# A change to a kernel

A Trainium2 kernel in Tile. Each change is traced through the code before it is run; then its result is given, and at the end why.

## The inputs

From the reference program:

~~~python
D_MODEL = 4096
BATCH = 1
SEQ = 256
DEPTH = 1
CHUNK = 64
N_LEFT_CHUNKS = 8
BAND = N_LEFT_CHUNKS + 1
A_WIDTH = D_MODEL // 2
A_HEAD_DIM = 128
A_HEADS = A_WIDTH // A_HEAD_DIM
REL_MAX = 128
REL_SIZE = REL_MAX + CHUNK
B_WIDTH = D_MODEL - A_WIDTH
POOL_WINDOWS = (2, 4, 8, 16)
B_GROUPS = len(POOL_WINDOWS)
B_GROUP_DIM = B_WIDTH // B_GROUPS
MIX_WIDTH = A_WIDTH + B_WIDTH
IN_COLS = 4 * A_WIDTH + 2 * B_WIDTH
XA_HEADS = 4
XA_HEAD_DIM = D_MODEL // 16
XA_WIDTH = XA_HEADS * XA_HEAD_DIM
N_MEM = 256
EPS = 1e-6
NEG_INF = -1e30
kernel_name = "hybrid_chunked_attn_multiscale_pool_block"
_drawn_inputs = setup_inputs
def setup_inputs(seed: int = 0) -> dict:
    key = jax.random.key(seed)
    ks = jax.random.split(key, 18)
    f32 = jnp.float32
    def nrm(k, shape, scale):
        return jax.random.normal(k, shape, f32) * scale
    def gain(k, shape):
        return 1.0 + 0.05 * jax.random.normal(k, shape, f32)
    return {
        "x": nrm(ks[0], (BATCH, SEQ, D_MODEL), 1.0),
        "mem": nrm(ks[1], (BATCH, N_MEM, D_MODEL), 1.0),
        "g_mix_pre": gain(ks[2], (DEPTH, D_MODEL)),
        "w_in": nrm(ks[3], (DEPTH, D_MODEL, IN_COLS), D_MODEL ** -0.5),
        "rel_bias": nrm(ks[4], (DEPTH, A_HEADS, REL_SIZE), 0.5),
        "w_pool": nrm(ks[5], (DEPTH, B_GROUPS, B_GROUP_DIM, B_GROUP_DIM), B_GROUP_DIM ** -0.5),
        "pool_scale": gain(ks[6], (DEPTH, B_WIDTH)),
        "w_out": nrm(ks[7], (DEPTH, MIX_WIDTH, D_MODEL), MIX_WIDTH ** -0.5),
        "g_mix_post": gain(ks[8], (DEPTH, D_MODEL)),
        "g_xa_pre": gain(ks[9], (DEPTH, D_MODEL)),
        "g_mem": gain(ks[10], (DEPTH, D_MODEL)),
        "w_xq": nrm(ks[11], (DEPTH, D_MODEL, XA_WIDTH), D_MODEL ** -0.5),
        "w_xk": nrm(ks[12], (DEPTH, D_MODEL, XA_WIDTH), D_MODEL ** -0.5),
        "w_xv": nrm(ks[13], (DEPTH, D_MODEL, XA_WIDTH), D_MODEL ** -0.5),
        "w_xo": nrm(ks[14], (DEPTH, XA_WIDTH, D_MODEL), XA_WIDTH ** -0.5),
        "g_xa_post": gain(ks[15], (DEPTH, D_MODEL)),
    }
def setup_inputs(seed=0):
    import zlib
    import numpy as np
    out = dict(_drawn_inputs(seed))
    spreads = {}
    factors = {}
    for name, (base, spread) in spreads.items():
        noise = np.random.default_rng([zlib.crc32(name.encode()), seed]).standard_normal(out[name].shape)
        drawn = base * np.exp(spread * noise) if base else spread * noise
        out[name] = __import__('jax').numpy.asarray(drawn.astype(out[name].dtype))
    for name, factor in factors.items():
        out[name] = (out[name] * factor).astype(out[name].dtype)
    return out
~~~

## The kernel

This version passes the check below.

~~~python
from contextlib import ExitStack
import numpy as np
import concourse.bass as bass
import concourse.tile as tile
from concourse import mybir
from concourse._compat import with_exitstack
from concourse.masks import make_identity
F32 = mybir.dt.float32
F32R = mybir.dt.float32r
AF = mybir.ActivationFunctionType
OP = mybir.AluOpType
AX = mybir.AxisListType
P = 128
S = 256
D = 4096
KT = D // P
NH = 16
HD = 128
XH = 4
XHD = 256
CHUNK = 64
REL_MAX = 128
EPS = 1e-6
SUB = 1024
WINDOWS = (2, 4, 8, 16)
NEG_INF = -1e30
G_MIX_PRE, G_MIX_POST, G_XA_PRE, G_MEM, G_XA_POST = 0, 32, 64, 96, 128
POOL_SCALE = 160
INV_COUNT = 176
NVEC = INV_COUNT + 4 * 16
XV_REST = 24
XO_HEAD = 6
XV_HEAD = 12
OUT_HEAD = 4
def stream_order():
    def cols(kind, c):
        return [[(kind, c, 8 * s + i) for i in range(8)] for s in range(KT // 8)]
    def strip(kind, g, k):
        return [(kind, g, k), (kind, g, k + 1)]
    subs = []
    for hg in range(4):
        subs += [strip("v", hg, k) for k in range(0, KT, 2)]
        for h in range(4 * hg, 4 * hg + 4):
            for c in (h, 16 + h, 48 + h):
                subs += cols("in", c)
    for g in range(4):
        for c in [64 + 4 * g + j for j in range(4)] + [80 + 4 * g + j for j in range(4)]:
            subs += cols("in", c)
        if g == 3:
            subs += [strip("xv", 0, k) for k in range(0, XV_HEAD, 2)]
        for c in (0, 2):
            subs += [[("pool", g, c + j, i) for j in range(2) for i in range(4)]]
    subs += [strip("xv", 0, k) for k in range(XV_HEAD, KT, 2)]
    for k in range(0, KT, 8):
        subs += [[("out", c, k + i) for i in range(8)] for c in range(OUT_HEAD)]
    for c in range(OUT_HEAD, KT):
        subs += cols("out", c)
    for k in range(0, KT, 2):
        subs += [[("xk", k)], [("xk", k + 1)]]
        if k < XV_REST:
            subs += [strip("xv", 1, k)]
    for c in range(8):
        subs += cols("xq", c)
    subs += [strip("xv", 1, k) for k in range(XV_REST, KT, 2)]
    for k in (0, 4):
        for c in range(0, XO_HEAD, 2):
            subs += [[("xo", c + j, k + i) for j in range(2) for i in range(4)]]
    for c in range(XO_HEAD, KT):
        subs += [[("xo", c, i) for i in range(8)]]
    return subs
@with_exitstack
def block_kernel(ctx: ExitStack, tc: tile.TileContext, x, mem, ws, relb, vecs, out):
    nc = tc.nc
    subs = stream_order()
    n = len(subs)
    LA = 3
    WB = LA + 1
    RAWB = 4
    XB = 3
    MB = 6
    const = ctx.enter_context(tc.tile_pool(name="const", bufs=1))
    big = ctx.enter_context(tc.tile_pool(name="big", bufs=1))
    wpool = ctx.enter_context(tc.tile_pool(name="wpool", bufs=1))
    xin = ctx.enter_context(tc.tile_pool(name="xin", bufs=XB))
    com = ctx.enter_context(tc.tile_pool(name="com", bufs=1))
    psum = ctx.enter_context(tc.tile_pool(name="psum", bufs=1, space=bass.MemoryType.PSUM))
    ctx.enter_context(tc.manual_schedule())
    free_banks = [f"b{j}" for j in range(8)]
    owner = {}
    def bank(name):
        tag = free_banks.pop(0)
        t = psum.tile([P, 512], F32, tag=tag, name=name)
        owner[id(t)] = (tag, t)
        return t
    def done(t):
        free_banks.append(owner.pop(id(t))[0])
    def buf(tag, shape, name, dtype=F32, bufs=1):
        return com.tile(shape, dtype, tag=tag, name=name, bufs=bufs)
    tasks, firsts = {}, {}
    def at(i, f, *a):
        tasks.setdefault(i, []).append((f, a))
    def first_at(i, f, *a):
        firsts.setdefault(i, []).append((f, a))
    def halves(name):
        t = [big.tile([P, 16, 512], F32R, tag=f"A{j}", name=f"{name}{j}") for j in range(2)]
        def part(kt, k=1):
            return t[kt // 16][:, kt % 16:kt % 16 + k, :]
        return part
    def pairs(ap):
        return ap.rearrange("p (a b) -> p a b", b=S)
    raws, Hs, Ls = {}, {}, {}
    def load_sub(s, cuts=1):
        if s < n:
            raws[s] = wpool.tile([P, SUB], F32, tag="raw", name="raw", bufs=RAWB)
            w = SUB // cuts
            for j in range(cuts):
                nc.sync.dma_start(raws[s][:, j * w:j * w + w], ws[s][:, j * w:j * w + w])
    def split_sub(s, cuts=1):
        if s >= n:
            return
        r = raws.pop(s)
        h = wpool.tile([P, SUB], F32R, tag="wh", name="wh", bufs=WB)
        l = wpool.tile([P, SUB], F32R, tag="wl", name="wl", bufs=WB)
        w = SUB // cuts
        for j in range(cuts):
            c = slice(j * w, j * w + w)
            nc.scalar.copy(h[:, c], r[:, c])
            nc.vector.tensor_sub(l[:, c], r[:, c], h[:, c].bitcast(F32))
        Hs[s], Ls[s] = h, l
    def load_x(src, c, store, tag, eng=None):
        store[c] = xin.tile([P, 2, S], F32, tag=tag, name=tag, bufs=XB)
        (eng or nc.sync).dma_start(store[c], src[c])
    def split_act(dst, src, g):
        nc.scalar.activation(dst[:, :S], src, AF.Copy, scale=g)
        nc.vector.scalar_tensor_tensor(dst[:, S:], src, g, dst[:, :S].bitcast(F32), op0=OP.mult, op1=OP.subtract)
    class Rms:
        def __init__(self, name):
            self.name = name
            self.acc = None
        def square(self, src):
            if self.acc is None:
                self.acc = buf("acc", [P, 2, S], f"acc_{self.name}")
                nc.scalar.activation(self.acc, src, AF.Square)
                self.sq = None
            else:
                self.sq = buf("sq", [P, 2, S], "sq", bufs=2)
                nc.scalar.activation(self.sq, src, AF.Square)
        def add(self):
            if self.sq is not None:
                nc.vector.tensor_add(self.acc, self.acc, self.sq)
                self.sq = None
        def sums(self, src=None, first=True, last=True):
            if first:
                self.p = bank("ms")
            src = self.acc if src is None else src
            for t in range(2):
                for j in range(2):
                    nc.tensor.matmul(self.p[:, t:t + 1], src[:, j, t * P:(t + 1) * P], ones[:, 0:1],
                                     start=first and t + j == 0, stop=last and j == 1, skip_group_check=True)
        def root(self):
            v = const.tile([P, 2], F32, name=f"v_{self.name}")
            nc.vector.tensor_scalar(v, self.p[:, 0:2], 1.0 / D, EPS, op0=OP.mult, op1=OP.add)
            done(self.p)
            self.r = const.tile([P, 2], F32, name=f"r_{self.name}")
            nc.gpsimd.tensor_tensor(out=self.r, in0=v, in1=half, op=OP.pow)
            self.dg = buf("dg", [P, 2, P], "dg")
            for t in range(2):
                nc.vector.tensor_scalar(self.dg[:, t, :], ident, self.r[:, t:t + 1], None, op0=OP.mult)
        def spread(self):
            self.q = bank("mr")
            nc.tensor.matmul(self.q[:, :S], ones, self.dg.rearrange("p a b -> p (a b)"), start=True, stop=True)
        def keep(self):
            self.R = buf("R", [P, S], f"R_{self.name}", bufs=2)
            nc.scalar.copy(self.R, self.q[:, :S])
            done(self.q)
        def all_at(self, i):
            at(i, self.sums)
            first_at(i + 1, self.root)
            at(i + 2, self.spread)
            first_at(i + 3, self.keep)
    def mm_cols(acc, H, L, kk, X, first, last):
        w = slice(kk * P, kk * P + P)
        nc.tensor.matmul(acc, H[:, w], X, start=first, stop=last, skip_group_check=True)
        nc.tensor.matmul(acc[:, :S], L[:, w], X[:, :S], start=False, stop=last, skip_group_check=True)
    def mm_strip(accs, H, L, kk, X, first, last):
        w = slice(kk * 512, kk * 512 + 512)
        for t in range(2):
            xh = X[:, t * P:(t + 1) * P]
            xl = X[:, S + t * P:S + (t + 1) * P]
            nc.tensor.matmul(accs[t], xh, H[:, w], start=first, stop=False)
            nc.tensor.matmul(accs[t], xl, H[:, w], start=False, stop=False)
            nc.tensor.matmul(accs[t], xh, L[:, w], start=False, stop=last)
    def mm_xk(accs, H, L, X, first, last):
        for j in range(8):
            o = accs[j // 2][:, (j % 2) * S:(j % 2) * S + S]
            w = slice(j * P, j * P + P)
            nc.tensor.matmul(o, H[:, w], X[:, :S], start=first and j % 2 == 0, stop=False, skip_group_check=True)
            nc.tensor.matmul(o, H[:, w], X[:, S:], start=False, stop=False, skip_group_check=True)
            nc.tensor.matmul(o, L[:, w], X[:, :S], start=False, stop=last, skip_group_check=True)
    def gather(acc, dst):
        t = buf("t1", [P, S], "t1", bufs=2)
        nc.scalar.copy(t, acc[:, S:])
        nc.vector.tensor_add(dst, acc[:, :S], t)
        done(acc)
    accs = {}
    where = {}
    for i, s in enumerate(subs):
        for t in s:
            where.setdefault(t[:-1], {})[t[-1]] = i
    def begin(*key):
        return min(where[key].values())
    def end(*key):
        return max(where[key].values())
    xch = {}
    rx = Rms("x")
    def x_prep(c):
        for j in range(2):
            kt = 2 * c + j
            split_act(xHL(kt)[:, 0, :], xch[c][:, j, :], gv[:, G_MIX_PRE + kt:G_MIX_PRE + kt + 1])
    def x_stat(c):
        rx.square(xch.pop(c))
        rx.add()
    rx.all_at(KT // 2 - LA + 2)
    hd = {}
    def head_v(hg):
        v = buf("v", [P, 2, 512], "v")
        a = accs.pop(("v", hg))
        for t in range(2):
            nc.scalar.activation(v[:, t, :], a[t], AF.Copy, scale=rx.r[:, t:t + 1])
            done(a[t])
        hd["v", hg] = v
    def scaled(key, dst, R):
        s = buf("t2", [P, S], "t2")
        gather(accs.pop(key), s)
        nc.vector.tensor_mul(dst, s, R.R)
    def head_qk(h, j):
        if j == 0:
            hd["qk", h] = buf("m0", [P, 2, S], "qk")
        scaled(("in", 16 * j + h), hd["qk", h][:, j, :], rx)
    def head_bias(h):
        hd["b", h] = buf("m1", [P, 512], "rb")[:, :384]
        nc.sync.dma_start(hd["b", h], relb[h])
    def head_scores(h):
        p = bank("sc")
        qk = hd.pop(("qk", h))
        nc.tensor.matmul(p[:, 0:P], qk[:, 0, 0:P], qk[:, 1, 0:P], start=True, stop=True)
        nc.tensor.matmul(p[:, P:384], qk[:, 0, P:S], qk[:, 1, :], start=True, stop=True)
        hd["s", h] = p
    parts = (slice(0, P), slice(P, 384))
    def head_max(h):
        e, p = buf("m2", [P, 512], "pr")[:, :384], hd.pop(("s", h))
        nc.vector.scalar_tensor_tensor(e, p[:, :384], HD ** -0.5, hd.pop(("b", h)), op0=OP.mult, op1=OP.add)
        done(p)
        st = buf("st", [P, 8], "st", bufs=2)
        for t, c in enumerate(parts):
            nc.vector.reduce_max(st[:, t:t + 1], e[:, c], axis=AX.X)
        nc.vector.tensor_scalar(st[:, 2:4], st[:, 0:2], -1.0, None, op0=OP.mult)
        hd["p", h] = e, st
    def head_exp(h):
        e, st = hd["p", h]
        for t, c in enumerate(parts):
            nc.scalar.activation(e[:, c], e[:, c], AF.Exp, bias=st[:, 2 + t:3 + t], accum_out=st[:, 4 + t:5 + t])
    def head_soft(h):
        e, st = hd.pop(("p", h))
        nc.vector.reciprocal(st[:, 6:8], st[:, 4:6])
        for t, c in enumerate(parts):
            nc.vector.tensor_scalar(e[:, c], e[:, c], st[:, 6 + t:7 + t], None, op0=OP.mult)
        hd["p", h] = e
    def head_turn(h):
        p, e = bank("pt"), hd.pop(("p", h))
        for j in range(3):
            nc.tensor.transpose(p[:, j * P:(j + 1) * P], e[:, j * P:(j + 1) * P], ident)
        hd["pt", h] = p
    def head_turned(h):
        t, p = buf("m3", [P, 512], "ptc")[:, :384], hd.pop(("pt", h))
        nc.scalar.copy(t, p[:, :384])
        done(p)
        hd["pt", h] = t
    def head_att(h):
        p, v, t = bank("at"), hd["v", h // 4], hd.pop(("pt", h))
        c = slice((h % 4) * P, (h % 4) * P + P)
        nc.tensor.matmul(p[:, :S], v[:, 0, c], t[:, 0:S], start=True, stop=False, skip_group_check=True)
        nc.tensor.matmul(p[:, P:S], v[:, 1, c], t[:, S:384], start=False, stop=True, skip_group_check=True)
        hd["at", h] = p
    ge = {}
    def silu_in(key):
        ge[key] = buf("ge", [P, 2, S], "ge")
        scaled(key, ge[key][:, 0, :], rx)
    def silu_exp(key):
        t = ge[key]
        nc.scalar.activation(t[:, 1, :], t[:, 0, :], AF.Exp, scale=-1.0)
    def silu(key, dst, scale=None):
        t = ge.pop(key)
        g, e = t[:, 0, :], t[:, 1, :]
        nc.vector.tensor_scalar(e, e, 1.0, None, op0=OP.add)
        nc.vector.reciprocal(e, e)
        if scale is None:
            nc.vector.tensor_mul(dst, g, e)
        else:
            nc.vector.scalar_tensor_tensor(dst, g, scale, e, op0=OP.mult, op1=OP.mult)
    def head_gate(h):
        hd["g", h] = buf("m5", [P, 512], "sg")[:, :S]
        silu(("in", 48 + h), hd["g", h])
    def head_y(h):
        p = hd.pop(("at", h))
        nc.vector.tensor_mul(yT["y"][:, h, :], p[:, :S], hd.pop(("g", h)))
        done(p)
    for hg in range(4):
        at(end("v", hg) + 1, head_v, hg)
    for h in range(NH):
        eq, ek, eg = (end("in", c) for c in (h, 16 + h, 48 + h))
        at(eq + 1, head_bias, h)
        at(eq + 1, head_qk, h, 0)
        at(ek + 1, head_qk, h, 1)
        at(ek + 3, head_scores, h)
        at(ek + 4, head_max, h)
        at(eg + 1, silu_in, ("in", 48 + h))
        at(ek + 6, head_exp, h)
        at(eg + 2, silu_exp, ("in", 48 + h))
        at(ek + 7, head_soft, h)
        at(eg + 4, head_gate, h)
        at(ek + 9, head_turn, h)
        at(ek + 10, head_turned, h)
        at(ek + 12, head_att, h)
        at(ek + 13, head_y, h)
    pg = {}
    def pool_u(g, c):
        if "uw" not in pg:
            pg["uw"] = buf("uw", [P, 8, S + 16], "uw")
            nc.vector.memset(pg["uw"][:, :, 0:16], 0.0)
        scaled(("in", 64 + 4 * g + c), pg["uw"][:, c, 16:], rx)
    def pool_sum(g, b, j):
        step, o = 1 << j, 4 + 2 * (1 - j % 2)
        src = pg["uw"][:, o:o + 2, :] if j else pg["uw"][:, 2 * b:2 * b + 2, :]
        o = 4 + 2 * (j % 2)
        nc.vector.tensor_add(pg["uw"][:, o:o + 2, 16:], src[:, :, 16:], src[:, :, 16 - step:S + 16 - step])
    def pool_d(g, b):
        if b == 0:
            pg["d", g] = buf("d", [P, 4, 512], "d", dtype=F32R)
        u = pg["uw"][:, 2 * b:2 * b + 2, :]
        o = 4 + 2 * (g % 2)
        w = pg["uw"][:, o:o + 2, :]
        f = buf("f", [P, 2, 16], "f")
        ic = gv[:, INV_COUNT + 16 * g:INV_COUNT + 16 * g + 16][:, None, :].to_broadcast([P, 2, 16])
        nc.vector.tensor_mul(f, w[:, :, 16:32], ic)
        d = w[:, :, 16:]
        nc.vector.scalar_tensor_tensor(d, d, 1.0 / WINDOWS[g], u[:, :, 16:], op0=OP.mult, op1=OP.subtract)
        nc.vector.tensor_sub(d[:, :, 0:16], f, u[:, :, 16:32])
    def pool_split(g, b):
        o = 4 + 2 * (g % 2)
        d = pg["uw"][:, o:o + 2, 16:]
        hl = pg["d", g][:, 2 * b:2 * b + 2, :]
        nc.scalar.copy(hl[:, :, :S], d)
        nc.vector.tensor_sub(hl[:, :, S:], d, hl[:, :, :S].bitcast(F32))
    def pool_gate(g, c):
        if c == 0:
            pg["g", g] = buf("v", [P, 4, S], "pg")
        k = POOL_SCALE + 4 * g + c
        silu(("in", 80 + 4 * g + c), pg["g", g][:, c, :], gv[:, k:k + 1])
    def pool_y(g, c):
        s = buf("t2", [P, S], "t2")
        gather(accs.pop(("pool", g, c)), s)
        nc.vector.tensor_mul(yT["y"][:, 16 + 4 * g + c, :], s, pg["g", g][:, c, :])
    for g in range(4):
        for c in range(4):
            at(end("in", 64 + 4 * g + c) + 1, pool_u, g, c)
            at(end("in", 80 + 4 * g + c) + 1, silu_in, ("in", 80 + 4 * g + c))
            at(end("in", 80 + 4 * g + c) + 2, silu_exp, ("in", 80 + 4 * g + c))
            at(end("in", 80 + 4 * g + c) + 3, pool_gate, g, c)
            at(end("pool", g, c) + 1, pool_y, g, c)
        for b in range(2):
            e = end("in", 64 + 4 * g + 3)
            slots = [e + k for k in ((2, 3, 4, 6, 8), (10, 11, 12, 14, 15))[b]]
            for j in range(g + 1):
                at(slots[j], pool_sum, g, b, j)
            at(slots[g + 1], pool_d, g, b)
            at(slots[g + 1] + 1, pool_split, g, b)
    mch, mHL = {}, {}
    rm = Rms("m")
    b = begin("in", 0) + 8
    for c in range(16):
        at(b + 6 * c, load_x, mem, c, mch, "min")
        at(b + 6 * c + 5, lambda c=c: rm.square(mch.pop(c)))
        at(b + 6 * c + 6, rm.add)
    rm.all_at(b + 6 * 15 + 8)
    count = [0]
    def m_prep(kt):
        mHL[kt] = buf(f"m{count[0] % MB}", [P, 512], "mhl", dtype=F32R)
        count[0] += 1
        split_act(mHL[kt], mch[kt // 2][:, kt % 2, :], gv[:, G_MEM + kt:G_MEM + kt + 1])
        if kt % 2:
            del mch[kt // 2]
    def m_pass(slots, lead, ahead):
        for kt, i in slots:
            if kt % 2 == 0:
                at(i - lead - ahead, load_x, mem, kt // 2, mch, "min")
            at(i - lead, m_prep, kt)
    m_pass(sorted(where["xv", 0].items()), 2, 3)
    m_pass(sorted(where["xk",].items()), 3, 3)
    m_pass([(k, i) for k, i in sorted(where["xv", 1].items()) if k >= XV_REST], 2, 2)
    kv = {}
    def xk_keep():
        kv["k"] = buf("uw", [P, 8, S], "k")
        for j, a in enumerate(accs.pop(("xk",))):
            nc.vector.tensor_mul(kv["k"][:, 2 * j:2 * j + 2, :], pairs(a), rm.R[:, None, :].to_broadcast([P, 2, S]))
            done(a)
    def xv_keep(s):
        if s == 0:
            kv["v"] = buf("d", [P, 8, S], "xv")
        for t, a in enumerate(accs.pop(("xv", s))):
            o = 4 * t + 2 * s
            nc.scalar.activation(kv["v"][:, o:o + 2, :], pairs(a), AF.Copy, scale=rm.r[:, t:t + 1])
            done(a)
    at(end("xk") + 1, xk_keep)
    for s in range(2):
        at(end("xv", s) + 1, xv_keep, s)
    yT = {}
    ry = Rms("y")
    def y_split(kt):
        if kt == 0:
            yT["hl"] = halves("yHL")
        dst, y = yT["hl"](kt, 2), yT["y"][:, kt:kt + 2, :]
        nc.scalar.copy(dst[:, :, :S], y)
        nc.vector.tensor_sub(dst[:, :, S:], y, dst[:, :, :S].bitcast(F32))
    for kt in range(0, KT, 2):
        at(begin("out", 0) - 5 + kt // 2, y_split, kt)
    def out_keep(c):
        if c == 0:
            yT["x2"] = big.tile([P, KT, S], F32, tag="Y", name="x2")
        gather(accs.pop(("out", c)), yT["x2"][:, c, :])
    def out_sq(c):
        ry.square(yT["x2"][:, c:c + 2, :])
    def out_add(c):
        ry.add()
        for k in (c, c + 1):
            nc.vector.tensor_scalar(yT["x2"][:, k, :], yT["x2"][:, k, :], gv[:, G_MIX_POST + k:G_MIX_POST + k + 1],
                                    None, op0=OP.mult)
    for c in range(KT):
        at(end("out", c) + 1, out_keep, c)
        if c % 2:
            at(end("out", c) + 2, out_sq, c - 1)
            at(end("out", c) + 3, out_add, c - 1)
    e_out = end("out", KT - 1)
    ry.all_at(e_out + 5)
    x2c, h2 = {}, {}
    r2 = Rms("2")
    def x2_sum(c):
        if c == 0:
            h2["hl"] = halves("h2HL")
        t = yT["x2"][:, 2 * c:2 * c + 2, :]
        nc.vector.tensor_mul(t, t, ry.R[:, None, :].to_broadcast([P, 2, S]))
        nc.vector.tensor_add(t, t, x2c.pop(c))
    def x2_split(c):
        r2.square(yT["x2"][:, 2 * c:2 * c + 2, :])
        for kt in (2 * c, 2 * c + 1):
            split_act(h2["hl"](kt)[:, 0, :], yT["x2"][:, kt, :], gv[:, G_XA_PRE + kt:G_XA_PRE + kt + 1])
        r2.add()
    b = e_out + 8
    room = begin("xq", 0) - b
    for c in range(KT // 2):
        i = b + (c * room) // (KT // 2)
        at(i - 4, load_x, x, c, x2c, "xin")
        at(i, x2_sum, c)
        at(i + 1, x2_split, c)
    r2.all_at(begin("xq", 0) + 1)
    xa = {}
    def xq_keep(c):
        if c == 0:
            xa["qe"] = buf("v", [P, 2, 512], "qe")
        scaled(("xq", c), xa["qe"][:, 0, (c % 2) * S:(c % 2) * S + S], r2)
    sc = XHD ** -0.5
    def xa_scores(h):
        p, q, k = bank("xs"), pairs(xa["qe"][:, 0, :]), kv["k"]
        for i in range(2):
            for j in range(2):
                nc.tensor.matmul(p[:, i * S:(i + 1) * S], q[:, j, i * P:(i + 1) * P], k[:, 2 * h + j, :],
                                 start=j == 0, stop=j == 1)
        xa["s", h] = p
    def xa_max(h):
        xa["st"] = buf("st", [P, 8], "xst", bufs=2)
        nc.vector.reduce_max(xa["st"][:, 0:2], pairs(xa["s", h]), axis=AX.X)
        nc.vector.tensor_scalar(xa["st"][:, 2:4], xa["st"][:, 0:2], -sc, None, op0=OP.mult)
    def xa_exp(h):
        p, e, st = xa.pop(("s", h)), pairs(xa["qe"][:, 1, :]), xa["st"]
        for i in range(2):
            nc.scalar.activation(e[:, i, :], p[:, i * S:(i + 1) * S], AF.Exp, bias=st[:, 2 + i:3 + i], scale=sc,
                                 accum_out=st[:, 4 + i:5 + i])
        done(p)
        xa["e", h] = e, st
    def xa_soft(h):
        e, st = xa.pop(("e", h))
        nc.vector.reciprocal(st[:, 6:8], st[:, 4:6])
        for i in range(2):
            nc.vector.tensor_scalar(e[:, i, :], e[:, i, :], st[:, 6 + i:7 + i], None, op0=OP.mult)
        xa["p", h] = e
    def xa_turn(h):
        p, e = bank("xt"), xa.pop(("p", h))
        for j in range(2):
            for i in range(2):
                nc.tensor.transpose(p[:, j * S + i * P:j * S + (i + 1) * P], e[:, i, j * P:(j + 1) * P], ident)
        xa["pt", h] = p
    def xa_turned(h):
        t, p = buf(("ge", "xt")[h % 2], [P, 2, S], "xtc"), xa.pop(("pt", h))
        nc.scalar.copy(t, pairs(p))
        done(p)
        xa["pt", h] = t
    def xa_att(h):
        p, t = bank("xat"), xa.pop(("pt", h))
        for d in range(2):
            for j in range(2):
                v = kv["v"][:, 4 * j + h, d * P:(d + 1) * P]
                nc.tensor.matmul(p[:, d * S:(d + 1) * S], v, t[:, j, :], start=j == 0, stop=j == 1)
        xa["at", h] = p
    def xa_out(h):
        if h == 0:
            xa["o"] = big.tile([P, 8, 512], F32R, tag="A1", name="xoHL")
        a = xa.pop(("at", h))
        p, o = pairs(a), xa["o"][:, 2 * h:2 * h + 2, :]
        nc.scalar.copy(o[:, :, :S], p)
        nc.vector.tensor_sub(o[:, :, S:], p, o[:, :, :S].bitcast(F32))
        done(a)
    for c in range(8):
        at(end("xq", c) + (1 if c else 2), xq_keep, c)
    e = end("xq", 7)
    for h in range(XH):
        i = end("xq", 2 * h + 1)
        at(i + 2, xa_scores, h)
        first_at(i + 3, xa_max, h)
        at(i + 3, xa_exp, h)
        first_at(i + 4, xa_soft, h)
    for h in (0, 1):
        i = end("xq", 2 * h + 1)
        at(i + 5, xa_turn, h)
        first_at(i + 6, xa_turned, h)
        at(e + 1, xa_att, h)
        first_at(e + 2, xa_out, h)
    at(e + 1, xa_turn, 2)
    first_at(e + 2, xa_turned, 2)
    at(e + 5, xa_turn, 3)
    first_at(e + 6, xa_turned, 3)
    e = end("xv", 1)
    for h in (2, 3):
        at(e + 2, xa_att, h)
        first_at(e + 3, xa_out, h)
    rz = Rms("z")
    def xo_keep(c):
        if c == 0:
            yT["y2"] = big.tile([P, KT, S], F32, tag="A0", name="y2")
        gather(accs.pop(("xo", c)), yT["y2"][:, c, :])
    def xo_sq(c):
        rz.square(yT["y2"][:, c:c + 2, :])
    def xo_add(c):
        if c < KT - 2:
            rz.add()
        for k in (c, c + 1):
            nc.vector.tensor_scalar(yT["y2"][:, k, :], yT["y2"][:, k, :], gv[:, G_XA_POST + k:G_XA_POST + k + 1],
                                    None, op0=OP.mult)
    for c in range(KT):
        e = end("xo", c) + 1
        at(e, xo_keep, c)
        if c % 2 and c < KT - 1:
            at(e + 1, xo_sq, c - 1)
            first_at(e + 2, xo_add, c - 1)
    def finish():
        xo_sq(KT - 2)
        rz.sums(rz.sq, first=False)
        rz.root()
        rz.spread()
        xo_add(KT - 2)
        R = rz.q[:, :S][:, None, :]
        y, z = yT["y2"], yT["x2"]
        def scale(a, b):
            nc.vector.tensor_mul(y[:, a:b, :], y[:, a:b, :], R.to_broadcast([P, b - a, S]))
        def add(eng, a, b):
            eng.tensor_add(y[:, a:b, :], y[:, a:b, :], z[:, a:b, :])
            (nc.scalar if eng is nc.gpsimd else nc.sync).dma_start(out[:, a:b, :], y[:, a:b, :])
        v, g = nc.vector, nc.gpsimd
        plan = ((scale, 0, 2), (add, v, 0, 2), (scale, 2, 4), (scale, 4, 8), (add, g, 4, 8), (add, v, 2, 4),
                (scale, 8, 12), (scale, 12, 16), (add, g, 12, 16), (add, v, 8, 12), (scale, 16, 20),
                (scale, 20, 24), (add, g, 20, 24), (add, v, 16, 20), (scale, 24, 28), (add, g, 24, 26),
                (scale, 28, 32), (add, v, 26, 28), (add, v, 28, 30), (add, v, 30, 32))
        for f, *a in plan:
            f(*a)
        done(rz.q)
    at(n - 1, lambda: rz.sums(last=False))
    at(n, finish)
    def mm(i):
        H, L = Hs.pop(i), Ls.pop(i)
        for kk, t in enumerate(subs[i]):
            kind, key, kt = t[0], t[:-1], t[-1]
            first, last = kt == 0, kt == {"pool": 3, "xo": 7}.get(kind, KT - 1)
            if kind == "xk":
                if first:
                    accs[key] = [bank("xk") for _ in range(4)]
                mm_xk(accs[key], H, L, mHL[kt], first, last)
                continue
            strip = kind in ("v", "xv")
            if first:
                accs[key] = [bank("va"), bank("vb")] if strip else bank("acc")
            if kind == "xv":
                X = mHL[kt]
            elif kind in ("v", "in"):
                X = xHL(kt)[:, 0, :]
            elif kind == "pool":
                X = pg["d", key[1]][:, kt, :]
            elif kind == "out":
                X = yT["hl"](kt)[:, 0, :]
            elif kind == "xq":
                X = h2["hl"](kt)[:, 0, :]
            else:
                X = xa["o"][:, kt, :]
            (mm_strip if strip else mm_cols)(accs[key], H, L, kk, X, first, last)
    gv = const.tile([P, NVEC], F32, name="gv")
    nc.sync.dma_start(gv, vecs)
    load_x(x, 0, xch, "xin", nc.scalar)
    load_sub(0, 2)
    for s in range(1, RAWB):
        if s < XB:
            load_x(x, s, xch, "xin")
        load_sub(s)
    ident = const.tile([P, P], F32, name="ident")
    make_identity(nc, ident)
    ones = const.tile([P, P], F32, name="ones")
    nc.vector.memset(ones, 1.0)
    half = const.tile([P, 2], F32, name="half")
    nc.vector.memset(half, -0.5)
    nc.scalar.activation(const.tile([P, 2], F32, name="warm"), half, AF.Exp)
    xHL = halves("xHL")
    yT["y"] = big.tile([P, KT, S], F32, tag="Y", name="y")
    for i in range(-LA, n + 1):
        s = i + LA
        for f, a in firsts.pop(i, []):
            f(*a)
        if s < KT // 2:
            x_prep(s)
        split_sub(s, 1 if s else 2)
        if s < KT // 2:
            x_stat(s)
            if s + XB < KT // 2:
                load_x(x, s + XB, xch, "xin")
        load_sub(s + RAWB)
        for f, a in tasks.pop(i, []):
            f(*a)
        if 0 <= i < n:
            mm(i)
    assert not tasks and not firsts, (sorted(tasks), sorted(firsts))
def weight_stream(w):
    def cols(a):
        return np.ascontiguousarray(a.reshape(a.shape[0] // P, P, -1))
    w_in, w_out, w_xo = cols(w["w_in"][0]), cols(w["w_out"][0]), cols(w["w_xo"][0])
    w_xq, w_xk, w_xv = cols(w["w_xq"][0]), cols(w["w_xk"][0]), cols(w["w_xv"][0])
    pool = [cols(w["w_pool"][0, g]) for g in range(4)]
    subs = stream_order()
    ws = np.empty((len(subs), P, SUB), np.float32)
    tiles = {"in": w_in, "out": w_out, "xq": w_xq, "xo": w_xo}
    for i, s in enumerate(subs):
        o = 0
        for t in s:
            kt = t[-1]
            if t[0] == "v":
                a = w_in[kt][:, 4096 + 512 * t[1]:4096 + 512 * t[1] + 512]
            elif t[0] == "xv":
                a = w_xv[kt][:, 512 * t[1]:512 * t[1] + 512]
            elif t[0] == "xk":
                a = w_xk[kt]
            elif t[0] == "pool":
                a = pool[t[1]][kt][:, P * t[2]:P * t[2] + P]
            else:
                a = tiles[t[0]][kt][:, P * t[1]:P * t[1] + P]
            ws[i, :, o:o + a.shape[1]] = a
            o += a.shape[1]
        assert o == SUB
    return ws
def bias_tiles(rel_bias):
    def tile_of(q0, nk):
        q, k = q0 + np.arange(P)[:, None], np.arange(nk)[None, :]
        b = rel_bias[0][:, np.clip(q - k, -(CHUNK - 1), REL_MAX) + CHUNK - 1]
        return np.where((k // CHUNK <= q // CHUNK)[None], b, np.float32(NEG_INF))
    return np.ascontiguousarray(np.concatenate([tile_of(0, P), tile_of(P, S)], axis=2).astype(np.float32))
def kernel(**inputs):
    import concourse.bacc as bacc
    from concourse.bass_utils import run_bass_kernel_spmd
    w = {k: np.asarray(v) for k, v in inputs.items()}
    def tokens(a):
        t = a[0].T.reshape(KT // 2, 2, P, S)
        return np.ascontiguousarray(t.transpose(0, 2, 1, 3))
    vecs = np.empty((P, NVEC), np.float32)
    for o, name in ((G_MIX_PRE, "g_mix_pre"), (G_MIX_POST, "g_mix_post"), (G_XA_PRE, "g_xa_pre"), (G_MEM, "g_mem"),
                    (G_XA_POST, "g_xa_post"), (POOL_SCALE, "pool_scale")):
        v = w[name][0].reshape(-1, P).T
        vecs[:, o:o + v.shape[1]] = v
    for g, win in enumerate(WINDOWS):
        vecs[:, INV_COUNT + 16 * g:INV_COUNT + 16 * g + 16] = 1.0 / np.minimum(np.arange(16) + 1, win)
    arrays = {
        "x_dram": tokens(w["x"]),
        "mem_dram": tokens(w["mem"]),
        "ws_dram": weight_stream(w),
        "relb_dram": bias_tiles(w["rel_bias"]),
        "vecs_dram": vecs,
    }
    nc = bacc.Bacc("TRN2", target_bir_lowering=False, num_devices=1)
    args = [nc.dram_tensor(k, a.shape, mybir.dt.from_np(a.dtype), kind="ExternalInput").ap() for k, a in arrays.items()]
    args.append(nc.dram_tensor("out_dram", (P, KT, S), F32, kind="ExternalOutput").ap())
    with tile.TileContext(nc) as tc:
        block_kernel(tc, *args)
    r = run_bass_kernel_spmd(nc, [arrays], core_ids=[0])
    o = r.results[0]["out_dram"]
    return np.ascontiguousarray(o.transpose(2, 1, 0).reshape(1, S, D))
~~~

## The check

Each version is built for the chip and then run in the instruction-level simulator with its race detector on. The run must end, and the outputs must be finite and agree with the reference within bounds. A version can fail by a data race, a semaphore race, a deadlock, NaN or inf, wrong values, a read of memory that it has not written, or a refusal by the build. The simulator fills memory that was never written with NaN and refuses most reads of bytes that still belong to an earlier tile. Tile gives a tile its slot at its first write; tiles of one tag take their slots in the order in which the code first writes them, while other ready work may be reordered; a deadlock over slots is found when the kernel is built. The race detector takes semaphore waits and drains, with what follows from them, as order. Queue order serves between TensorE's matmuls and transposes, except in the row-tile case below; on another engine it does not order a compute instruction's write after an earlier compute instruction's read, whatever the distance. It also counts as data races, when nothing orders them, two engines on one PSUM bank and 32-partition quadrant, reads included; two matmuls from different row tiles of one tiling mode into one bank and quadrant; and two Pool instructions in which different Q7 cores both read or both write the same 16 partitions, the cores being counted from each operand's start partition. A wait on an engine's compute instruction covers its earlier compute instructions. Most reads of SBUF or PSUM bytes last written under another tensor's name are refused, padding included.

## Change 1, to the kernel above

~~~diff
--- before.py
+++ after.py
@@ -30,28 +30,32 @@
 NVEC = INV_COUNT + 4 * 16
 XV_REST = 24
 XO_HEAD = 6
-XV_HEAD = 12
 OUT_HEAD = 4
 def stream_order():
     def cols(kind, c):
         return [[(kind, c, 8 * s + i) for i in range(8)] for s in range(KT // 8)]
     def strip(kind, g, k):
         return [(kind, g, k), (kind, g, k + 1)]
+    def pool(g):
+        return [[("pool", g, c + j, i) for j in range(2) for i in range(4)] for c in (0, 2)]
     subs = []
     for hg in range(4):
         subs += [strip("v", hg, k) for k in range(0, KT, 2)]
         for h in range(4 * hg, 4 * hg + 4):
             for c in (h, 16 + h, 48 + h):
                 subs += cols("in", c)
+    xv = [strip("xv", 0, k) for k in range(0, KT, 2)]
     for g in range(4):
-        for c in [64 + 4 * g + j for j in range(4)] + [80 + 4 * g + j for j in range(4)]:
+        for j, c in enumerate([64 + 4 * g + j for j in range(4)] + [80 + 4 * g + j for j in range(4)]):
             subs += cols("in", c)
-        if g == 3:
-            subs += [strip("xv", 0, k) for k in range(0, XV_HEAD, 2)]
-        for c in (0, 2):
-            subs += [[("pool", g, c + j, i) for j in range(2) for i in range(4)]]
-    subs += [strip("xv", 0, k) for k in range(XV_HEAD, KT, 2)]
+            if j % 2 if g else j == 7:
+                subs.append(xv.pop(0))
+        if g < 3:
+            subs += pool(g)
+    subs += xv
     for k in range(0, KT, 8):
+        if k == 16:
+            subs += pool(3)
         subs += [[("out", c, k + i) for i in range(8)] for c in range(OUT_HEAD)]
     for c in range(OUT_HEAD, KT):
         subs += cols("out", c)
@@ -377,25 +381,24 @@
             at(slots[g + 1] + 1, pool_split, g, b)
     mch, mHL = {}, {}
     rm = Rms("m")
-    b = begin("in", 0) + 8
-    for c in range(16):
-        at(b + 6 * c, load_x, mem, c, mch, "min")
-        at(b + 6 * c + 5, lambda c=c: rm.square(mch.pop(c)))
-        at(b + 6 * c + 6, rm.add)
-    rm.all_at(b + 6 * 15 + 8)
     count = [0]
-    def m_prep(kt):
+    def m_prep(kt, stat):
         mHL[kt] = buf(f"m{count[0] % MB}", [P, 512], "mhl", dtype=F32R)
         count[0] += 1
         split_act(mHL[kt], mch[kt // 2][:, kt % 2, :], gv[:, G_MEM + kt:G_MEM + kt + 1])
         if kt % 2:
-            del mch[kt // 2]
-    def m_pass(slots, lead, ahead):
+            c = mch.pop(kt // 2)
+            if stat:
+                rm.square(c)
+    def m_pass(slots, lead, ahead, stat=False):
         for kt, i in slots:
             if kt % 2 == 0:
                 at(i - lead - ahead, load_x, mem, kt // 2, mch, "min")
-            at(i - lead, m_prep, kt)
-    m_pass(sorted(where["xv", 0].items()), 2, 3)
+            at(i - lead, m_prep, kt, stat)
+            if stat and kt % 2:
+                at(i - lead + 1, rm.add)
+    m_pass(sorted(where["xv", 0].items()), 2, 3, True)
+    rm.all_at(end("xv", 0) + 1)
     m_pass(sorted(where["xk",].items()), 3, 3)
     m_pass([(k, i) for k, i in sorted(where["xv", 1].items()) if k >= XV_REST], 2, 2)
     kv = {}
@@ -413,7 +416,7 @@
             done(a)
     at(end("xk") + 1, xk_keep)
     for s in range(2):
-        at(end("xv", s) + 1, xv_keep, s)
+        at(end("xv", s) + (1 if s else 2), xv_keep, s)
     yT = {}
     ry = Rms("y")
     def y_split(kt):
@@ -422,8 +425,8 @@
         dst, y = yT["hl"](kt, 2), yT["y"][:, kt:kt + 2, :]
         nc.scalar.copy(dst[:, :, :S], y)
         nc.vector.tensor_sub(dst[:, :, S:], y, dst[:, :, :S].bitcast(F32))
-    for kt in range(0, KT, 2):
-        at(begin("out", 0) - 5 + kt // 2, y_split, kt)
+    for c in range(KT // 2):
+        at(begin("out", 0) + (min(c - 3, -1) if c < 4 else c - 4 if c < 14 else c - 3), y_split, 2 * c)
     def out_keep(c):
         if c == 0:
             yT["x2"] = big.tile([P, KT, S], F32, tag="Y", name="x2")
~~~

### Trace

**Step 1. The hunks in order.**
- Hunk 1 drops `XV_HEAD` and reorders the stream: one `xv` strip after some `in` columns, `pool(0..2)` after their groups, and `pool(3)` inside the `out` block before `k == 16`. It touches the PSUM accumulators, the weight slots, and the lifetimes of `pg["d", 3]` and the `xv` banks.
- Hunk 2 removes the separate pass over `mem`. The sum of squares moves into `m_prep`, which touches tags `min`, `acc`, `sq` and `m0`..`m5`. `rm.all_at` becomes `end("xv", 0) + 1`.
- Hunk 3 moves `xv_keep(0)` from end + 1 to end + 2; tag `d`, two banks, `rm.r`.
- Hunk 4 re-times `y_split`; tags `A0`, `A1`, tile `Y`.

**Step 2. The stream in numbers.** `if j % 2 if g else j == 7` parses as `(j % 2) if g else (j == 7)`. The list `xv` holds 16 strips. Group 0 pops 1, and groups 1, 2 and 3 pop 4 each, so 13 are gone and `subs += xv` appends 3.

Let e be `end("in", 64 + 4*3 + 3)` in group 3, and E be `end("xv", 0)`. After e come 1 strip, 8 column subs, 1 strip, 8 column subs, 1 strip and the last 3 strips, so E = e + 22. The last `in` sub is E - 4. `out` with k = 0 takes E+1..E+4, k = 8 takes E+5..E+8, `pool(3)` takes E+9 and E+10, k = 16 takes E+11..E+14, and k = 24 takes E+15..E+18. The host still packs the tiles in the order in which the kernel reads them, because `weight_stream` follows the same list.

**Step 3. Statistics of `mem`.** Does `rm.add` run before the next `rm.square` overwrites `self.sq`? In the tail, strips sit at i, i+1, i+2. For chunk c the calls register `m_prep` at i-2 and `rm.add` at i-1. Chunk c+1 then registers its `m_prep` at i-1, after that add in the list, so the add comes first. The first chunk goes to `acc` and sets `sq = None`, and the add skips it. The last add is at E-1 and the sums at E+1. This part holds.

**Step 4. `min` and `mhl` slots.** A load is at i-5 and its last read at i-2. In the tail, the load of chunk c+3 falls in slot i_c - 2, registered after the two `m_prep` calls of c; three `min` slots suffice. `mHL[kt]` and `mHL[kt+6]` share a tag; the later one is prepared at the earliest in slot i_kt + 1, after `mm(i_kt)`. The head tiles under `m0`..`m5` end at eg + 9 at the latest, and the first strip comes 33 subs after the last head's gate. No slot here waits on later code.

**Step 5. `rm.r` before `xv_keep(0)`.** `rm.sums` runs at E+1, `rm.root` by `first_at` at E+2, and `xv_keep(0)` as a task at E+2, after the firsts. So `scale=rm.r[:, t:t + 1]` reads a tile already written; the move by one slot serves exactly this. `acc` and `dg` of `rx` ended long before.

**Step 6. Banks.** At E+1 the open ones are `va`, `vb`, `ms` and `out` 0. At E+9 there are four `out` accumulators plus two for `pool(3)`; at E+10 `pool_y` for c = 0 and 1 frees two before `mm` opens two more. The count stays within 8.

**Step 7. `y_split`.** c = 0..3 run at E-2, E-1, E, E; the last `xHL` reader is `mm(E-4)`, so `A0` is free in code order. c = 4..7 run at E+1..E+4, before k = 8 at E+5. c = 8..11 run at E+5..E+8, before E+11. c = 12 and 13 run at E+9 and E+10. c = 14 and 15 run at E+12 and E+13, and need `pool_y(3, ·)` at E+10 and E+11. Each source row is written before its split, and `x2` takes `Y` only at E+16.

**Step 8. Tag `d`.** `pool_d` creates `pg["d", g] = buf("d", [P, 4, 512], "d", dtype=F32R)`, and `xv_keep(0)` creates `kv["v"] = buf("d", [P, 8, S], "xv")`. `buf` defaults to `bufs=1`, so both share one slot. Is the older tile finished when the newer one is first written?

`pool_split(3, 0)` and `pool_split(3, 1)` write `pg["d", 3]` at e+9 and e+16. Its readers are the matmuls with `X = pg["d", key[1]][:, kt, :]` in `mm(E+9)` and `mm(E+10)`. The first write of `kv["v"]` is the activation in `xv_keep(0)` at E+2. Before the change, `pool(3)` came before the last strips of `xv`, so its readers preceded that write. Now two readers come seven and eight subs after it.

**Step 9. What the write waits for.** A tile's slot is released only after all its accessors. The activation `nc.scalar.activation(kv["v"][:, o:o + 2, :], ...)` therefore waits for the matmuls of subs E+9 and E+10.

Those matmuls need `Hs[E+9]`, which `split_sub(E+9)` makes at iteration E+6 with `nc.scalar.copy(h[:, c], r[:, c])`. That copy stands on ScalarE behind the blocked activation from E+2, under `tc.manual_schedule()`. The Trainium skill's PSUM page states that the ScalarE queue is strict FIFO, so the copy cannot pass it.

**Step 10. Is there a way out?** Even if the copies could move ahead, `wh` has WB = 4 slots. The `out` subs E+1..E+8 must pass first, and `y_split` copies at E+3 and later also stand on ScalarE behind the activation; `out` k = 8 reads them. The chain is: `xv_keep` waits for the `pool(3)` matmuls, these wait for their weight copies on ScalarE, and those copies stand behind `xv_keep`. The cycle does not depend on timing.

Could it instead show as a read of another tile's bytes? That would need the slot to be handed over with readers still outstanding, which the release rule excludes. The wait comes first.

**Step 11. Remaining lifetimes.** `pg["g", 3]` under tag `v` lives until E+11, and the next user, `qe`, comes with `xq`. `uw` is next taken by `xk_keep`. Neither conflicts. The new operands are of kinds the engines take: ScalarE reads of PSUM and SBUF, and VectorE adds in SBUF.

**Step 12. Forecast.** The statistics, the banks and the `y_split` timing hold. The one fault is tag `d` with one slot: `kv["v"]` is first written at E+2 while `pg["d", 3]` still has readers at E+9 and E+10, and those readers depend on ScalarE work queued behind that write. It is certain on every schedule, and the build's search over slots should report it as a deadlock.

Verdict before the run: it deadlocks (chance of passing: 4 in 100).

### Result

The version deadlocked.

~~~text
DeadlockException: Deadlock detected!
Tile xv_10379 (needed by I-10380, InstActivation from kernel.py::415) is waiting for a slot of tag 'd' of pool 'com' (bufs=1); all of that tag's slots are held by d_9920.
Tile raw_10405 (needed by I-10406, InstDMACopy from kernel.py::121) is waiting for a slot of tag 'raw' (without tag= or offset=, a tile's tag is its name) of pool 'wpool' (bufs=4); all of that tag's slots are held by raw_10294, raw_10318, raw_10340, raw_10377.
If the tiles on a line above must be live at the same time, raise bufs= for their tag or give some of them another tag.
  line 707, in kernel: with tile.TileContext(nc) as tc:
~~~

## Trying a fix

Steps 8 to 10 found this: `xv_10379`, first written by activation I-10380 in `xv_keep(0)`, waits for the one slot of tag `d`, held by `d_9920`, which is `pg["d", 3]`. The `raw_10405` line is the blocked ScalarE's consequence. `xv_keep(0)` can be moved behind `mm(E+10)`.

~~~diff
--- before.py
+++ after.py
@@ -417,5 +417,5 @@
     at(end("xk") + 1, xk_keep)
     for s in range(2):
-        at(end("xv", s) + (1 if s else 2), xv_keep, s)
+        at(end("xv", s) + (1 if s else 11), xv_keep, s)
     yT = {}
     ry = Rms("y")
~~~

At E+11 both `pool(3)` readers are already issued, so tag `d` frees without later ScalarE work. The price is that `va` and `vb` stay open: with four `out` accumulators and two for `pool(3)` they make exactly eight banks at E+9, and `pool_y` returns two before `mm(E+10)` opens two. `ms` and `mr` are returned by E+4. No SBUF is added. A fault hidden by the deadlock remains the main risk. Chance of passing: 90 in 100.

The patched version passed the check.

The pass confirms that `xv_keep(0)` after `mm(E+10)` ends the slot cycle; the patched version was not run on a chip. The patch cures the fault. E+11 is the earliest task slot after both readers. It gives up the early release of `va` and `vb`, which leaves no spare bank at E+9 and E+10. Placing `pool(3)` back before the last `xv` strips would also mend it, but takes back part of the change.

## Why change 1 failed

The slot rule of the check decides: a tag with one slot passes to the next tile only after the last access to the older one, and `buf` defaults to `bufs=1`. A write that must wait for a read cannot stand ahead of work that the read needs on the same in-order queue. Before the change, `pool(3)` stood before the last `xv` strips, so its reads preceded `xv_keep(0)`.

On a chip. The build stops while the instructions are being ordered, so no program exists and nothing reaches a chip.

The trace in hindsight. Step 8 decided it, by setting the write at E+2 against readers in `mm(E+9)` and `mm(E+10)`; step 9 closed the cycle through ScalarE. Step 10 argued from `wh` slots and `y_split`; the message shows `raw` also full, which fits the same blocked copies: at iteration E+3 the raw tiles of subs E+6 to E+9 fill its four slots, and the load of E+10 waits. Step 9 leaned on `tc.manual_schedule()` keeping code order, whose definition is not printed; the message agrees with it. Step 6 gives the banks with `xv_keep(0)` at E+2; in the patched version `va` and `vb` bring the six of E+9 and E+10 to eight. That version passes with the `mem` statistics, the stream order and the `y_split` timing of the change intact.

To carry over. When a change moves a consumer later in a fixed instruction order, find the later tile that takes over its slot; with one slot that is the next tile of the tag. Check that the moved reader still comes before that tile's first write or, if it does not, that nothing the reader needs stands behind that write, following in-order queues and slot waits back from the reader.
